# A change to a kernel

A Trainium2 kernel in Tile for eight cores. Each change is traced through the code before it is run; then its result is given, and at the end why.

## The inputs

From the reference program:

~~~python
D_MODEL = 1024
BATCH = 1
SEQ = 512
DEPTH = 2
N_BRANCH = 4
BRANCH_WIDTH = D_MODEL // N_BRANCH
HEAD_DIM = 64
NSA_HEADS = BRANCH_WIDTH // HEAD_DIM
NSA_CMP_LEN = 32
NSA_CMP_STRIDE = 16
NSA_CMP_HIDDEN = 2 * HEAD_DIM
NSA_SEL_LEN = 64
NSA_N_SEL = 16
NSA_WINDOW = 512
NSA_FORCE_BONUS = 1.0e4
POOL_WINDOWS = (2, 4, 8, 16)
POOL_GROUP = BRANCH_WIDTH // len(POOL_WINDOWS)
CONV_WIDTH = 3
FOX_HEADS = BRANCH_WIDTH // HEAD_DIM
ROPE_THETA = 500000.0
ROPE_DIM = HEAD_DIM // 4
Q_BLOCK = 128
NORM_EPS = 1e-6
MASK_VALUE = -1e30
IN_SPLITS = (
    NSA_HEADS * HEAD_DIM,
    6 * HEAD_DIM,
    3 * NSA_HEADS,
    BRANCH_WIDTH,
    3 * BRANCH_WIDTH,
    3 * BRANCH_WIDTH,
    FOX_HEADS,
    N_BRANCH * BRANCH_WIDTH,
    N_BRANCH * D_MODEL,
)
D_IN = sum(IN_SPLITS)
kernel_name = "hybrid_nsa_pool_conv_fox_parallel"
_drawn_inputs = setup_float32
def setup_float32(seed: int = 0) -> dict:
    key = jax.random.key(0)
    ks = jax.random.split(key, 20)
    f32 = jnp.float32
    nrm = lambda k, shape, scale: jax.random.normal(k, shape, f32) * scale
    cmp_in = NSA_CMP_LEN * HEAD_DIM
    return {
        "x": nrm(ks[0], (BATCH, SEQ, D_MODEL), 1.0),
        "norm_g": 1.0 + nrm(ks[1], (DEPTH, D_MODEL), 0.05),
        "w_in": nrm(ks[2], (DEPTH, D_MODEL, D_IN), D_MODEL ** -0.5),
        "fox_f_bias": 3.0 + nrm(ks[3], (DEPTH, FOX_HEADS), 0.5),
        "cmp_pos": nrm(ks[4], (DEPTH, 2, NSA_CMP_LEN, HEAD_DIM), 0.1),
        "cmp_w1": nrm(ks[5], (DEPTH, 2, cmp_in, NSA_CMP_HIDDEN), cmp_in ** -0.5),
        "cmp_b1": nrm(ks[6], (DEPTH, 2, NSA_CMP_HIDDEN), 0.02),
        "cmp_w2": nrm(ks[7], (DEPTH, 2, NSA_CMP_HIDDEN, HEAD_DIM), NSA_CMP_HIDDEN ** -0.5),
        "cmp_b2": nrm(ks[8], (DEPTH, 2, HEAD_DIM), 0.02),
        "pool_w": nrm(ks[9], (DEPTH, len(POOL_WINDOWS), POOL_GROUP, POOL_GROUP), POOL_GROUP ** -0.5),
        "pool_scale": 1.0 + nrm(ks[10], (DEPTH, BRANCH_WIDTH), 0.1),
        "conv_w": nrm(ks[11], (DEPTH, CONV_WIDTH, BRANCH_WIDTH), CONV_WIDTH ** -0.5),
        "w_branch": nrm(ks[12], (DEPTH, N_BRANCH, BRANCH_WIDTH, D_MODEL), BRANCH_WIDTH ** -0.5),
        "w_out": nrm(ks[13], (DEPTH, D_MODEL, D_MODEL), D_MODEL ** -0.5),
        "final_norm_g": 1.0 + nrm(ks[14], (D_MODEL,), 0.05),
    }
def setup_float32(seed=0):
    import zlib
    import numpy as np
    out = dict(_drawn_inputs(seed))
    spreads = {}
    factors = {'cmp_pos': 4.669, 'cmp_b1': 22.653, 'cmp_b2': 8.0}
    for name, (base, spread) in spreads.items():
        noise = np.random.default_rng([zlib.crc32(name.encode()), seed]).standard_normal(out[name].shape)
        drawn = base * np.exp(spread * noise) if base else spread * noise
        out[name] = __import__('jax').numpy.asarray(drawn.astype(out[name].dtype))
    for name, factor in factors.items():
        out[name] = (out[name] * factor).astype(out[name].dtype)
    return out
def setup_inputs():
    return {k: jnp.asarray(v).astype(jnp.bfloat16) for k, v in setup_float32(0).items()}
~~~

## The kernel

This version passes the check below. Parts that the changes do not touch are left out, as marked.

~~~python
import numpy as np
import ml_dtypes
import concourse.bass as bass
from concourse import mybir
DT = mybir.dt.bfloat16
F32 = mybir.dt.float32
AF = mybir.ActivationFunctionType
ALU = mybir.AluOpType
AX = mybir.AxisListType
GROUP = [list(range(8))]
EIGHT = ("core_a", "core_b", "hbm")
FOUR = ("core_a", "core_b")
DEPTH = 2
NEG = -1e30
EPS = 1e-6
BUDGET = 6.0
C_KV, C_G, C_POOL, C_CONV, C_FQ, C_FK, C_FV, C_FF, C_GATE, C_MERGE = (
    256, 640, 652, 908, 1676, 1932, 2188, 2444, 2448, 3472)
def input_shard_spec():
    return {
        "x": (None, EIGHT, None),
        "w_branch": (None, None, None, EIGHT),
        "conv_w": (None, None, EIGHT),
        "pool_scale": (None, EIGHT),
        "pool_w": (None, FOUR, None, "hbm"),
        "fox_f_bias": (None, ("core_b", "hbm")),
        "cmp_w1": (None, None, None, EIGHT),
        "cmp_b1": (None, None, EIGHT),
    }
def _tables():
    bf = ml_dtypes.bfloat16
    half, dim = 8, 64
    inv = 500000.0 ** (-np.arange(half, dtype=np.float32) / half)
    def cs(pos):
        ang = np.asarray(pos, np.float32)[None, :] * inv[:, None]
        c = np.ones((dim, len(pos)), np.float32)
        s = np.zeros((dim, len(pos)), np.float32)
        c[0:8] = np.cos(ang)
        c[8:16] = np.cos(ang)
        s[0:8] = np.sin(ang)
        s[8:16] = np.sin(ang)
        return c, s
    c, s = cs(np.arange(512))
    rope = np.stack([np.concatenate([c, c]), np.concatenate([s, s])], 1)
# ... lines 45 to 73 left out
    for wi, w in enumerate((2, 4, 8, 16)):
        for v in range(2):
            for tp in range(128):
                for t in range(144):
                    if tp <= t < tp + w:
                        band[wi, tp, v, t] = 1.0 / (min(t + 1, w) if v == 0 else w)
                    if t == tp:
                        band[wi, tp, v, t] -= 1.0
    scol = np.zeros((128, 1), np.float32)
    scol[65, 0] = -1.0
    return dict(
        rope=rope.astype(bf), ropeq=ropeq.reshape(256, 512).astype(bf), ropec=ropec.astype(bf),
        rot=rot128.astype(bf), rotdup=rotdup.astype(bf), mask=mask.reshape(256, 256).astype(bf),
        cmask=cmask.reshape(256, 64).astype(bf),
        band=band.reshape(512, 288).astype(bf),
        scol=scol, ident=np.eye(128, dtype=np.float32).astype(bf),
    )
def kernel(tc, ins, outs):
# ... lines 92 to 94 left out
    pid = nc.sync.partition_id()
    head = nc.sync.snap(pid % 4)
    par = nc.sync.snap(pid // 4)
    grp = nc.sync.snap(pid // 2)
    vpid = nc.vector.partition_id()
    vhead = nc.vector.snap(vpid % 4)
    vpar64 = nc.vector.snap((vpid // 4) * 64)
    mm_ = nc.tensor.matmul
    queue = []
    pace = {"on": False, "after": None}
    def wait_for(inst, other):
        tc.add_manual_dep(inst.ins, other.ins.name,
                          mybir.DependencyInfo(mybir.DependencyClass.Sync, mybir.DependencyReason.DATA),
                          reason="load pacing")
    def ld(out, in_, us=0.2):
        inst = nc.sync.dma_start(out=out, in_=in_)
        if pace["after"] is not None:
            wait_for(inst, pace["after"])
            pace["after"] = None
        if pace["on"]:
            ahead = us
            for prev, t in reversed(queue):
                ahead += t
                if ahead > BUDGET:
                    wait_for(inst, prev)
                    break
        queue.append((inst, us))
    with tc.manual_schedule(), tc.sbuf_pool(name="w", bufs=1) as wp, tc.sbuf_pool(name="a", bufs=1) as ap, \
            tc.sbuf_pool(name="t", bufs=1) as tp, \
            tc.psum_pool(name="pm", bufs=3) as pm, tc.psum_pool(name="psc", bufs=3) as psc, \
            tc.psum_pool(name="po", bufs=2) as po:
        def T(pool, shape, dt=DT, name=None, tag=None):
            return pool.tile(shape, dt, name=name, tag=tag or name)
        ones = T(wp, [128, 128], name="ones")
        nc.vector.memset(ones[:], 1.0)
        xin = T(wp, [64, 1024], name="xin")
        ld(out=xin[:], in_=ins["x"][0])
        ident = T(wp, [128, 128], name="ident")
        ld(out=ident[:], in_=tab["ident"][:, :])
        ngn = T(wp, [24, 128], name="ngn")
        nc.scalar.dma_start(out=ngn[0:16, :], in_=ins["norm_g"][:, :].rearrange("l (k p) -> (l k) p", p=128))
# ... lines 136 to 145 left out
        W = [dict() for _ in range(DEPTH)]
        def wcols(l, off, n):
            return ins["w_in"][l, :, bass.ds(off, n)].rearrange("(k p) c -> p k c", p=128)
        def load_kv(l):
            w = W[l]
            w["kv"] = T(wp, [128, 8, 384], name=f"wkv{l}")
            ld(out=w["kv"][:], in_=ins["w_in"][l, :, C_KV:C_KV + 384].rearrange("(k p) c -> p k c", p=128), us=2.4)
            if l == 0:
                ld(out=rot[:], in_=tab["rot"][:, :])
                ld(out=ropek[:], in_=tab["rope"][:, :, bass.ds(pid * 64, 64)])
        def load_p(l):
            w = W[l]
            w["2"] = T(wp, [128, 8, 128], name=f"w2{l}")
            wf = T(wp, [128, 8, 4], name=f"wf{l}")
            w["wf"] = wf
            ld(out=wf[:], in_=ins["w_in"][l, :, C_FF:C_FF + 4].rearrange("(k p) c -> p k c", p=128), us=0.45)
            ld(out=w["2"][:, :, 0:64], in_=wcols(l, head * 64 + C_FK, 64), us=0.73)
            ld(out=w["2"][:, :, 96:128], in_=wcols(l, pid * 32 + (C_CONV + 512), 32), us=0.45)
        def load_p4(l):
            w = W[l]
            w["4"] = T(wp, [128, 8, 128], name=f"w4{l}")
            ld(out=w["4"][:, :, 0:32], in_=wcols(l, pid * 32 + C_CONV, 32), us=0.45)
            ld(out=w["4"][:, :, 32:64], in_=wcols(l, pid * 32 + (C_CONV + 256), 32), us=0.45)
            ld(out=w["4"][:, :, 64:96], in_=wcols(l, pid * 32 + (C_GATE + 256), 32), us=0.45)
            ld(out=w["4"][:, :, 96:128], in_=wcols(l, pid * 32 + (C_GATE + 512), 32), us=0.45)
        def load_q(l):
            w = W[l]
            w["q"] = T(wp, [128, 8, 128], name=f"wq{l}")
            ld(out=w["q"][:, :, 0:64], in_=wcols(l, head * 64 + C_FQ, 64), us=0.73)
            ld(out=w["q"][:, :, 64:128], in_=wcols(l, head * 64, 64), us=0.73)
            if l == 0:
                ld(out=rotdup[:], in_=tab["rotdup"][:, :, :])
                ld(out=ropeq[:], in_=tab["ropeq"][bass.ds(par * 128, 128), :].rearrange("p (a f) -> p a f", a=2))
                ld(out=scol[:], in_=tab["scol"][:, :])
# ... lines 180 to 195 left out
        def load_c1(l):
            w = W[l]
            w["c1"] = c1
            for kv in range(2):
                ld(out=w["c1"][64 * kv:64 * kv + 64, :, 16 * kv:16 * kv + 16],
                   in_=ins["cmp_w1"][l, kv].rearrange("(o d) c -> d o c", d=64), us=0.9)
            w["ng"] = T(wp, [128, 8, 3], name=f"wng{l}")
            w["ngr"] = T(wp, [128, 8, 3, 4], name=f"wngr{l}")
            ld(out=w["ngr"][:].rearrange("p k b h -> p k (b h)"),
               in_=ins["w_in"][l, :, C_G:C_G + 12].rearrange("(k p) c -> p k c", p=128))
        def load_rest(l):
            w = W[l]
            w["tk"] = T(wp, [128, 8, 128], name=f"wtk{l}")
            ld(out=w["tk"][:, :, 0:64], in_=wcols(l, grp * 64 + C_POOL, 64), us=0.73)
            ld(out=w["tk"][:, :, 64:128], in_=wcols(l, head * 64 + C_FV, 64), us=0.73)
            if l == 0:
                ld(out=mask[:], in_=tab["mask"][bass.ds(par * 128, 128), :])
# ... lines 213 to 223 left out
        def load_m(l):
# ... lines 225 to 229 left out
                for s in range(2):
                    ld(out=bz[64 * s:64 * s + 64, j, s],
                       in_=ins["w_branch"][l, 3 * j].rearrange("(q g) c -> q g c", g=4))
            w["bp"] = T(wp, [128, 2, 2, 128], name=f"wbp{l}")
            for j in range(2):
                for g in range(2):
                    ld(out=w["bp"][:, j, g, :],
                       in_=ins["w_branch"][l, 1 + j].rearrange("(r g p) c -> g r p c", g=2, p=16)[g])
            w["o"] = T(wp, [128, 8, 1024], name=f"wo{l}")
            for q in range(4):
                ld(out=w["o"][:, 2 * q:2 * q + 2, :],
                   in_=ins["w_out"][l, 256 * q:256 * q + 256].rearrange("(k p) c -> p k c", p=128), us=1.55)
        def derive_a(l):
            w = W[l]
            nc.vector.tensor_copy(w["2"][:, :, 64:96], w["wf"][:, :, bass.ds(vhead, 1)].to_broadcast([128, 8, 32]))
            f = T(wp, [128, 8], F32, name=f"smallf{l}")
            w["f"] = f
            nc.vector.memset(f[:], 1.0)
            nc.vector.tensor_scalar(f[64:96, 1:2], w["small"][64:96, 4:5], -1.0, None, op0=ALU.mult)
        def derive_post(l):
            w = W[l]
            ppt = po.tile([128, 32], DT, name="ppt", tag="o")
            nc.tensor.transpose(ppt[:], w["posn"][:].rearrange("o v d -> o (v d)"), ident[0:32, 0:32])
            w["post"] = T(wp, [128, 32], name=f"post{l}")
            nc.vector.tensor_copy(w["post"][:], ppt[:])
        def derive_b(l):
            w = W[l]
            f, small = w["f"], w["small"]
            nc.vector.tensor_copy(f[0:32, 2:3], small[0:32, 5:6])
            w["pb"] = T(wp, [32, 2], F32, name=f"pb{l}")
            ppb = po.tile([32, 1], F32, name="ppb", tag="o")
            for o in range(32):
                mm_(ppb[:], lhsT=c1[:, o, :], rhs=w["post"][:, o:o + 1], start=(o == 0), stop=(o == 31))
            nc.vector.tensor_tensor(w["pb"][:, 0:1], ppb[:], f[0:32, 2:3], op=ALU.add)
            nc.vector.tensor_scalar(w["pb"][:, 1:2], w["pb"][:, 0:1], 0.5, None, op0=ALU.mult)
        def derive_d(l):
            w = W[l]
            f, small = w["f"], w["small"]
            nc.vector.tensor_scalar(f[64:96, 0:1], small[64:96, 0:1], 0.5, None, op0=ALU.mult)
            nc.vector.tensor_copy(f[0:64, 4:5], small[0:64, 6:7])
            cw = T(wp, [32, 3], F32, name=f"cw{l}")
            nc.vector.tensor_scalar(cw[:], small[0:32, 1:4], 0.5, None, op0=ALU.mult)
            for k in range(3):
                nc.vector.tensor_scalar(cd[0:32, k, 96:128], ident[0:32, 0:32], cw[:, k:k + 1], None, op0=ALU.mult)
            nc.vector.tensor_copy(w["ng"][:].unsqueeze(3), w["ngr"][:, :, :, bass.ds(vhead, 1)])
        wrm = T(wp, [128, 1], F32, name="wrm")
        nc.vector.memset(wrm[:], 0.0)
        idw = T(wp, [128, 2], name="idw")
        nc.vector.tensor_copy(idw[:, 0:1], ones[:, bass.ds(vhead, 1)])
        nc.vector.tensor_copy(idw[:, 1:2], ones[:, bass.ds(vpar64, 1)])
        c1 = T(wp, [128, 32, 32], name="wc1")
        nc.gpsimd.memset(c1[:], 0.0)
        load_kv(0)
        load_small(0, nc.gpsimd.dma_start)
        load_p(0)
        load_p4(0)
        load_q(0)
        load_c1(0)
        pw = T(wp, [128, 128], name="pw")
        nc.gpsimd.memset(pw[:], 0.0)
        load_rest(0)
        cd = T(wp, [128, 3, 128], name="cd")
        bz = T(wp, [128, 2, 2, 4, 128], name="wbz")
        qfa = T(ap, [128, 256], name="qfa")
        kfa = T(ap, [128, 512], name="kfa")
        qns = T(ap, [128, 256], name="qns")
        qnw = T(ap, [128, 256], name="qnw")
        up = T(ap, [128, 514], name="up")
        tkv = T(ap, [128, 4, 129], name="tkv")
        vsw = T(ap, [128, 4, 2, 65], name="vsw")
        kct = T(ap, [128, 32], name="kct")
        vc = T(ap, [128, 65], name="vc")
        Pc = T(ap, [128, 256], name="Pc")
        zero2 = T(ap, [128, 512], name="zero2")
        hT = [[T(ap, [128, 4, 512], name=f"hT{l}{a}") for a in range(2)] for l in range(DEPTH)]
        kvA = [T(ap, [128, 3, 512], name=f"kvA{l}") for l in range(DEPTH)]
        hidA = [T(ap, [128, 2, 32], name=f"hidA{l}") for l in range(DEPTH)]
        opA = [T(ap, [128, 4, 512], name=f"opA{l}") for l in range(DEPTH)]
        onA = [[T(ap, [128, 4, 256], name=f"onA{l}{j}") for j in range(2)] for l in range(DEPTH)]
        acA = [[T(ap, [128, 8, 64], name=f"acA{l}{j}") for j in range(2)] for l in range(DEPTH)]
        shared = [t[:] for ts in (hT[0], hT[1], kvA, hidA, opA, onA[0], onA[1], acA[0], acA[1]) for t in ts]
        with tc.collective(replica_groups=GROUP, shared_outs=shared, sems=20) as cc:
            sems = list(cc.sems)
            def bcast(dst_tile, dst, src, **pat):
                sem = sems.pop(0)
                inc = cc.remote_dma_broadcast_einops(dst, src, remote_sem=sem, **pat)
                cc.wait_inc(sem, inc, acquire=[dst_tile[:]])
            def dummy(n):
                d = psc.tile([128, 128], F32, name="dum", tag="s")
                for _ in range(n):
                    mm_(d[:], lhsT=ones[:], rhs=ones[:], start=True, stop=True)
            def act_set(fn):
                d = T(tp, [128, 1], F32, name="warm")
                nc.scalar.activation(d[:], wrm[:], fn)
            act_set(AF.Sqrt)
            dummy(16)
            xT = T(ap, [128, 8, 64], F32, name="xT0")
            px = psc.tile([128, 8, 64], DT, name="px", tag="s")
            for k in range(8):
                nc.tensor.transpose(px[:, k, :], xin[:, k * 128:(k + 1) * 128], ident[0:64, 0:64])
            png_ = po.tile([128, 24], DT, name="pngt", tag="o")
            nc.tensor.transpose(png_[:], ngn[:], ident[0:24, 0:24])
            ng = T(wp, [128, 3, 8], F32, name="ng")
            nc.vector.tensor_copy(ng[:].rearrange("p l k -> p (l k)"), png_[:])
            epsc = T(wp, [128, 1], F32, name="epsc")
            nc.vector.memset(epsc[:], EPS)
            sq = None
            def square(xT, lo, hi):
                nc.scalar.activation(sq[:, lo:hi], xT[:, lo:hi], AF.Square)
            def norm(xT, gi, name, emit):
                if gi:
                    dummy(10)
                ps = psc.tile([128, 64], F32, name="pss", tag="s")
                for k in range(8):
                    mm_(ps[:], lhsT=ones[:], rhs=sq[:, k, :], start=(k == 0), stop=(k == 7))
                dummy(20 if gi else 14)
                xg = T(tp, [128, 8, 64], F32, name="xg")
                nc.vector.tensor_tensor(xg[:], xT[:], ng[:, gi, :].unsqueeze(2).to_broadcast([128, 8, 64]), op=ALU.mult)
                ms = T(tp, [128, 64], F32, name="ms")
                nc.scalar.activation(ms[:], ps[:], AF.Sqrt, bias=epsc[:], scale=1.0 / 1024)
                rs = T(tp, [128, 64], F32, name="rs")
                nc.vector.reciprocal(rs[:], ms[:])
                h = T(ap, [128, 8, 64], name=name)
                for a in range(2):
                    pace["h"] = nc.vector.tensor_tensor(h[:, 4 * a:4 * a + 4], xg[:, 4 * a:4 * a + 4],
                                                        rs[:].unsqueeze(1).to_broadcast([128, 4, 64]), op=ALU.mult)
                    emit(a, h[:, 4 * a:4 * a + 4])
                return h
            sq = T(tp, [128, 8, 64], name="sq")
            square(px, 0, 8)
            nc.vector.tensor_copy(xT[:], px[:])
            for l in range(DEPTH):
                w = W[l]
                h = norm(xT, l, f"hown{l}", lambda a, s: bcast(
                    hT[l][a], hT[l][a][:].rearrange("p k (r f) -> p k r f", r=8), s, repeat="R p k f -> S p k R f"))
                act_set(AF.Softplus)
                pkv = psc.tile([128, 3, 64], F32, name="pkv", tag="s")
                for m in (1, 2, 0):
                    for k in range(8):
                        mm_(pkv[:, m, :], lhsT=w["kv"][:, k, 128 * m:128 * m + 128], rhs=h[:, k, :],
                            start=(k == 0), stop=(k == 7))
                kvo = T(tp, [128, 3, 64], name="kvo")
                kvs = T(tp, [64, 2, 64], name="kvs")
                nc.vector.tensor_copy(kvs[:], pkv[0:64, 1:3, :])
                nc.scalar.copy(kvo[:, 0, :], pkv[:, 0, :])
                nc.scalar.copy(kvo[0:64, 2, :], pkv[64:128, 1, :])
                nc.scalar.copy(kvo[64:128, 2, :], pkv[64:128, 2, :])
                derive_post(l)
                prot = psc.tile([64, 2, 64], F32, name="prot", tag="s")
                mm_(prot[:].rearrange("p a f -> p (a f)"), lhsT=rot[0:64, 0:64],
                    rhs=kvs[:].rearrange("p a f -> p (a f)"), start=True, stop=True)
                r1 = T(tp, [64, 2, 64], name="r1")
                nc.vector.tensor_tensor(r1[:], kvs[:], ropek[0:64, 0, :].unsqueeze(1).to_broadcast([64, 2, 64]), op=ALU.mult)
                r2 = T(tp, [64, 2, 64], name="r2")
                nc.vector.tensor_tensor(r2[:], prot[:], ropek[0:64, 1, :].unsqueeze(1).to_broadcast([64, 2, 64]), op=ALU.mult)
                for a in range(2):
                    nc.vector.tensor_tensor(kvo[64 * a:64 * a + 64, 1, :], r1[:, a], r2[:, a], op=ALU.add)
                bcast(kvA[l], kvA[l][:].rearrange("p a (r f) -> p a r f", r=8), kvo[:], repeat="R p a f -> S p a R f")
                derive_a(l)
                f = w["f"]
                if l == 1:
                    dummy(18)
                else:
                    dummy(14)
                if l == 0:
                    load_small(1, nc.gpsimd.dma_start)
                    nc.gpsimd.memset(bz[0:64, :, 1], 0.0)
                    nc.gpsimd.memset(bz[64:128, :, 0], 0.0)
                    nc.gpsimd.memset(cd[:], 0.0)
                    nc.vector.memset(qfa[64:128, :], 0.0)
                    nc.vector.memset(qfa[64:66, :], 1.0)
# ... lines 401 to 411 left out
                if l == 1:
                    pace["after"] = pace["h"]
                    load_q(1)
                    load_c1(1)
                    load_rest(1)
                    load_m(1)
                hq = T(ap, [128, 8, 4, 64], name=f"hq{l}", tag="hq")
                def hq_(k):
                    return hq[:, k].rearrange("p i f -> p (i f)")
                def hall(k):
                    return hT[l][k // 4][:, k % 4, :]
                def ptile(name, n):
                    return pm.tile([128, n], F32, name=name, tag="m")
                def pmm(p, wt, rhs, ks=range(8)):
                    for k in ks:
                        mm_(p[:], lhsT=wt(k), rhs=rhs(k), start=(k == 0), stop=(k == 7))
                def hqcopy(a):
                    nc.vector.tensor_copy(hq[:, 4 * a:4 * a + 4].rearrange("p k i f -> p (k i) f"),
                                          hT[l][a][:].rearrange("p k (i c) -> p (k i) c", c=128)[:, :, bass.ds(vpar64, 64)])
                tm = T(ap, [128, 4, 512], name="tm")
                def merge(i):
                    p = ptile("pmg", 512)
                    pmm(p, lambda k: w["m"][:, k, i, :], hall)
                    nc.scalar.activation(tm[:, i, :], p[:], AF.Tanh, scale=0.5)
                p2 = ptile("p2", 512)
                p4 = ptile("p4", 512)
                pmm(p2, lambda k: w["2"][:, k, :], hall, range(4))
                hqcopy(0)
                pmm(p4, lambda k: w["4"][:, k, :], hall, range(4))
                pmm(p2, lambda k: w["2"][:, k, :], hall, range(4, 8))
                hqcopy(1)
                fz = T(tp, [128, 2, 512], F32, name="fz")
                R = slice(64, 66)
                nc.scalar.activation(fz[R, 0], p2[R, :], AF.Softplus, bias=f[R, 1:2], scale=-1.0)
                act_set(AF.Exp)
                nc.scalar.copy(kfa[0:64, :], p2[0:64, :])
                pq = psc.tile([128, 256], F32, name="pq", tag="s")
                pmm(pq, lambda k: w["q"][:, k, :], hq_)
                qs = T(tp, [128, 256], name="qs")
                nc.vector.tensor_tensor_scan(fz[R, 1], fz[R, 0], zero2[R, :], 0.0, op0=ALU.add, op1=ALU.add)
                nc.vector.tensor_scalar(qs[:], pq[:], 0.125, None, op0=ALU.mult)
                chi = T(tp, [128, 512], name="chi")
                nc.vector.tensor_copy(chi[R], fz[R, 1])
                nc.vector.scalar_tensor_tensor(kfa[R], chi[R], scol[R, 0:1], fz[R, 1], op0=ALU.mult, op1=ALU.add)
                if l == 1:
                    derive_d(1)
                nc.scalar.mul(qfa[0:64, :], pq[0:64, :], 0.125)
                pmm(p4, lambda k: w["4"][:, k, :], hall, range(4, 8))
                if l == 1:
                    derive_b(1)
                kvf = kvA[l][:].rearrange("p a f -> p (a f)")
                phid = po.tile([32, 32], F32, name="phid", tag="o")
                for o in range(32) if l == 1 else ():
                    mm_(phid[:], lhsT=c1[:, o, :], rhs=kvf[:, o:o + 497:16], start=(o == 0), stop=(o == 31))
                pv = psc.tile([128, 4, 128], DT, name="pv", tag="s")
                for t in range(4):
                    nc.tensor.transpose(pv[:, t, :], kvA[l][:, 2, t * 128:(t + 1) * 128], ident[:])
                nc.scalar.copy(vsw[:, :, :, 0:64], pv[:].rearrange("p t (a f) -> p t a f", a=2))
                pqr = psc.tile([128, 2, 256], F32, name="pqr", tag="s")
                for a in range(2):
                    mm_(pqr[:, a, :], lhsT=rotdup[:, a, :], rhs=qs[:], start=True, stop=True)
                q1 = T(tp, [128, 2, 256], name="q1")
                nc.vector.tensor_tensor(q1[:], pqr[:], ropeq[:], op=ALU.mult)
                nc.vector.tensor_tensor(qns[0:64, :], q1[0:64, 0, :], q1[0:64, 1, :], op=ALU.add)
                nc.vector.tensor_tensor(qnw[64:128, :], q1[64:128, 0, :], q1[64:128, 1, :], op=ALU.add)
# ... lines 477 to 496 left out
                tg = T(tp, [128, 512], name="tg")
                nc.scalar.activation(tg[64:128, :], p4[64:128, :], AF.Tanh, scale=0.5)
                nc.vector.tensor_tensor(up[0:32, 2:514], p2[96:128, :], cx[0:32, :], op=ALU.mult)
                G = T(tp, [128, 512], name="G")
                nc.vector.scalar_tensor_tensor(G[64:128, :], tg[64:128, :], 1.0, p4[64:128, :], op0=ALU.add, op1=ALU.mult)
                def kn(a, b):
                    return kvA[l][:, 1, 128 * a:128 * b]
                def kf(a, b):
                    return kfa[:, 128 * a:128 * b]
                units = {"s": (qns, kn), "w": (qnw, kn), "f": (qfa, kf)}
                E = {}
                P = {}
                def scores(n, t, pool=psc, tag="s"):
                    q, kb = units[n]
                    wd = 256 * (t + 1)
                    sc = pool.tile([128, wd], F32, name="sc", tag=tag)
                    mm_(sc[:], lhsT=q[:, 128 * t:128 * t + 128], rhs=kb(0, 2 * (t + 1)), start=True, stop=False)
                    mm_(sc[:, wd - 256:wd], lhsT=ident[:], rhs=mask[:], start=False, stop=True)
                    mx = T(tp, [128, 1], F32, name=f"mx{n}{t}")
                    nc.vector.reduce_max(mx[:], sc[:], axis=AX.X, negate=True)
                    E[n, t] = T(tp, [128, wd], name=f"E{n}{t}")
                    nc.scalar.activation(E[n, t][:], sc[:], AF.Exp, bias=mx[:])
                def trans(n, t, eng):
                    nb = 2 * (t + 1)
                    pT = psc.tile([128, nb, 128], DT, name="pT", tag="s")
                    for b in range(nb):
                        nc.tensor.transpose(pT[:, b, :], E[n, t][:, 128 * b:128 * b + 128], ident[:])
                    P[n, t] = T(tp, [128, nb, 128], name=f"P{n}{t}")
                    (nc.scalar.copy if eng == "a" else nc.vector.tensor_copy)(P[n, t][:], pT[:])
                ptk = pm.tile([128, 4, 128], F32, name="ptk", tag="m")
                for t in range(4):
                    for k in range(8):
                        mm_(ptk[:, t, :], lhsT=hT[l][k // 4][:, k % 4, 128 * t:128 * t + 128], rhs=w["tk"][:, k, :],
                            start=(k == 0), stop=(k == 7))
                scores("s", 0)
                scores("w", 0)
                scores("s", 1)
                nc.scalar.copy(tkv[:, :, 0:128], ptk[:])
                pg = ptile("pg", 256)
                pmm(pg, lambda k: w["g"][:, k, :], hq_)
                scores("w", 1, pm, "m")
                png = po.tile([128, 2, 3], F32, name="png", tag="o")
                for t in range(2):
                    for k in range(8):
                        mm_(png[:, t, :], lhsT=hq_(k)[:, t * 128:(t + 1) * 128], rhs=w["ng"][:, k, :],
                            start=(k == 0), stop=(k == 7))
                sg = T(tp, [128, 2, 3], F32, name="sg")
                nc.scalar.activation(sg[:], png[:], AF.Tanh, scale=0.5)
                trans("s", 0, "a")
                scores("f", 0)
                scores("f", 1)
                tgn = T(tp, [128, 256], name="tgn")
                nc.scalar.activation(tgn[:], pg[:], AF.Tanh, scale=0.5)
                trans("w", 0, "v")
                pkv2 = po.tile([64, 4, 32], F32, name="pkv2", tag="o")
                pkc = pkv2[:, 0:2, :]
                pvc = pkv2[0:32, 2:4, :].rearrange("p a f -> p (a f)")
                mm_(pkc[:, 0, :], lhsT=w["c2"][:, 0, :], rhs=hidA[l][:, 0, :], start=True, stop=True)
                mm_(pvc, lhsT=hidA[l][:, 1, :], rhs=w["c2"][:, 1, :], start=True, stop=True)
                kcr = T(tp, [64, 31], name="kcr")
                nc.vector.tensor_scalar(kcr[:], pkc[:, 0, 0:31], 0.5, f[0:64, 4:5], op0=ALU.mult, op1=ALU.add)
                nc.vector.scalar_tensor_tensor(vc[0:31, 0:64], pkv2[0:31, 2:4, :].rearrange("p a f -> p (a f)"), 0.5, w["b2v"][:], op0=ALU.mult, op1=ALU.add)
                trans("s", 1, "a")
                ppl = pm.tile([128, 512], F32, name="ppl", tag="m")
# ... lines 561 to 577 left out
                ppc = pm.tile([128, 512], F32, name="ppc", tag="m")
# ... lines 579 to 583 left out
                scc = psc.tile([128, 2, 32], F32, name="scc", tag="s")
# ... lines 585 to 595 left out
                bcast(opA[l], opA[l][:].rearrange_multi_partition("(r p) g f -> r p g f", p=16),
                      opc[64:128, :].rearrange_multi_partition("(g p) f -> g p f", p=16),
                      repeat="R g p f -> S R p g f")
                def pvmm(dst, n, V, t):
                    nb = 2 * (t + 1)
                    for b in range(nb):
                        mm_(dst, lhsT=P[n, t][:, b, :], rhs=V(b), start=(b == 0), stop=(b == nb - 1))
                oT = [T(tp, [64, 256], name=f"oT{j}") for j in range(2)]
                ob = [T(tp, [128, 2, 64], name=f"ob{j}") for j in range(2)]
                def out_T(j):
                    ptr = po.tile([64, 256], DT, name="ptr", tag="o")
                    for t in range(2):
                        nc.tensor.transpose(ptr[:, t * 128:(t + 1) * 128], ob[j][:, t, :], ident[:])
                    nc.vector.scalar_tensor_tensor(oT[j][:], ptr[:], 0.5 if j else 0.25, Gn[64 * j:64 * j + 64, :],
                                                   op0=ALU.mult, op1=ALU.mult)
                    bcast(onA[l][j], onA[l][j][:].rearrange_multi_partition("(r p) g f -> r p g f", p=16),
                          oT[j][:].rearrange_multi_partition("(p g) f -> p g f", g=4),
                          repeat="R p g f -> S R p g f")
                pof = po.tile([128, 2, 65], F32, name="pof", tag="o")
                for t in range(2):
                    pvmm(pof[:, t, :], "f", lambda b: tkv[:, b, 64:129], t)
                pot = psc.tile([128, 2, 3, 65], F32, name="pot", tag="s")
# ... lines 618 to 620 left out
                pcT = psc.tile([32, 256], DT, name="pcT", tag="s")
# ... lines 622 to 640 left out
                nc.vector.tensor_tensor(o2[:], om[:, :, 0, :], om[:, :, 1, :], op=ALU.add)
                nc.vector.tensor_tensor(ob[0][:], o2[:], om[:, :, 2, :], op=ALU.add)
                pmm(pmg3, lambda k: w["m"][:, k, 3, :], hall, range(4, 8))
                nc.scalar.activation(tm[:, 3, :], pmg3[:], AF.Tanh, scale=0.5)
                merge(1)
                out_T(0)
                acc = [T(tp, [128, 512], name=f"ac{i}") for i in range(4)]
                def branch(i):
                    pb = ptile("pb", 512)
                    dst = acc[i]
                    if i in (1, 2):
                        for g in range(2):
                            mm_(pb[:], lhsT=w["bp"][:, i - 1, g, :], rhs=opA[l][:, 2 * (i - 1) + g, :],
                                start=(g == 0), stop=(g == 1))
                        nc.vector.scalar_tensor_tensor(dst[:], tm[:, i, :], 1.0, pb[:], op0=ALU.add, op1=ALU.mult)
                        return
                    j = i // 3
                    pbv = pb[:].rearrange("p (i s f) -> p s i f", s=2, f=64)
                    for s in range(2):
                        for g in range(4):
                            mm_(pbv[:, s], lhsT=bz[:, j, s, g, :], rhs=onA[l][j][:, g, :], start=(g == 0), stop=(g == 3))
                    nc.vector.scalar_tensor_tensor(dst[:], tm[:, i, :], 1.0, pb[:], op0=ALU.add, op1=ALU.mult)
                def exchange(buf, src):
                    bcast(buf, buf[:], src[:].rearrange("p (s f) -> p s f", s=8), rearrange="R p S f -> S p R f")
                branch(1)
                merge(2)
                branch(3)
                branch(2)
                nc.vector.tensor_tensor(acc[1][:], acc[1][:], acc[3][:], op=ALU.add)
                nc.vector.tensor_tensor(acc[1][:], acc[1][:], acc[2][:], op=ALU.add)
                exchange(acA[l][0], acc[1])
                merge(0)
                act_set(AF.Sqrt)
                tmv = tm[:, 0, :].rearrange("p (i s f) -> p s i f", s=2, f=64)
                dv = acc[0][:].rearrange("p (i s f) -> p s i f", s=2, f=64)
                for s in range(2):
                    pb = pm.tile([128, 4, 64], F32, name="pb", tag="m")
                    for g in range(4):
                        mm_(pb[:].rearrange("p i f -> p (i f)"), lhsT=bz[:, 0, s, g, :], rhs=onA[l][0][:, g, :],
                            start=(g == 0), stop=(g == 3))
                    pace["acc"] = nc.vector.scalar_tensor_tensor(dv[:, s], tmv[:, s], 1.0, pb[:], op0=ALU.add, op1=ALU.mult)
                exchange(acA[l][1], acc[0])
                if l == 0:
                    pace["after"] = pace["acc"]
                    load_p4(1)
                sq = T(tp, [128, 8, 64], name="sq")
                xn = T(ap, [128, 8, 64], F32, name=f"xT{l + 1}")
                parts = [(lo, hi, pm.tile([128, hi - lo, 64], F32, name="pwo", tag="m")) for lo, hi in ((0, 6), (6, 8))]
                def outproj(j, lo, hi, p):
                    for c in range(lo, hi):
                        for k in range(8):
                            mm_(p[:, c - lo, :], lhsT=w["o"][:, k, c * 128:(c + 1) * 128], rhs=acA[l][j][:, k, :],
                                start=(j == 0 and k == 0 and c == lo), stop=(j == 1 and k == 7), skip_group_check=True)
                for lo, hi, p in parts:
                    outproj(0, lo, hi, p)
                dummy(8)
                for lo, hi, p in parts:
                    outproj(1, lo, hi, p)
                    nc.vector.scalar_tensor_tensor(xn[:, lo:hi], p[:], 0.5, xT[:, lo:hi], op0=ALU.mult, op1=ALU.add)
                    square(xn, lo, hi)
                xT = xn
            def finish(a, hs):
                pf = psc.tile([128, 2, 128], DT, name="pf", tag="s")
                for k in range(4):
                    nc.tensor.transpose(pf[64 * (k // 2):64 * (k // 2) + 64, k % 2, :], hs[:, k, :], ident[:])
                fo = T(ap, [128, 256], name=f"fo{a}")
                (nc.scalar.copy if a == 0 else nc.vector.tensor_copy)(fo[:], pf[:].rearrange("p k f -> p (k f)"))
                dst = hT[0][a]
                fin = dst[:].rearrange("p k (x f) -> p (k x) f", x=2)
                bcast(dst, fin, fo[:], repeat="R p f -> S p R f")
                for b in range(2):
                    nc.sync.dma_start(
                        out=out[0].rearrange("(r p) c -> p r c", r=8)[:, :, 512 * a + 256 * b:512 * a + 256 * b + 256],
                        in_=fin[64 * b:64 * b + 64])
            norm(xT, 2, "hfin", finish)
~~~

## The check

Each version is built for the chip and then run in the instruction-level simulator with its race detector on. The run must end, and the outputs must be finite and agree with the reference within bounds. A version can fail by a data race, a semaphore race, a deadlock, NaN or inf, wrong values, a read of memory that it has not written, or a refusal by the build. The simulator fills memory that was never written with NaN and refuses most reads of bytes that still belong to an earlier tile. Tile gives a tile its slot at its first write; tiles of one tag take their slots in the order in which the code first writes them, while other ready work may be reordered; a deadlock over slots is found when the kernel is built.

## Change 1, to the kernel above

~~~diff
--- before.py
+++ after.py
@@ -14,6 +14,7 @@
 NEG = -1e30
 EPS = 1e-6
 BUDGET = 6.0
+PIECES = ((0, 2), (2, 4), (4, 8))
 C_KV, C_G, C_POOL, C_CONV, C_FQ, C_FK, C_FV, C_FF, C_GATE, C_MERGE = (
     256, 640, 652, 908, 1676, 1932, 2188, 2444, 2448, 3472)
 def input_shard_spec():
@@ -101,7 +102,7 @@
     vpar64 = nc.vector.snap((vpid // 4) * 64)
     mm_ = nc.tensor.matmul
     queue = []
-    pace = {"on": False, "after": None}
+    pace = {"on": False, "after": None, "budget": BUDGET}
     def wait_for(inst, other):
         tc.add_manual_dep(inst.ins, other.ins.name,
                           mybir.DependencyInfo(mybir.DependencyClass.Sync, mybir.DependencyReason.DATA),
@@ -115,7 +116,7 @@
             ahead = us
             for prev, t in reversed(queue):
                 ahead += t
-                if ahead > BUDGET:
+                if ahead > pace["budget"]:
                     wait_for(inst, prev)
                     break
         queue.append((inst, us))
@@ -236,6 +237,7 @@
                     ld(out=w["bp"][:, j, g, :],
                        in_=ins["w_branch"][l, 1 + j].rearrange("(r g p) c -> g r p c", g=2, p=16)[g])
             w["o"] = T(wp, [128, 8, 1024], name=f"wo{l}")
+            pace["budget"] = 4.0
             for q in range(4):
                 ld(out=w["o"][:, 2 * q:2 * q + 2, :],
                    in_=ins["w_out"][l, 256 * q:256 * q + 256].rearrange("(k p) c -> p k c", p=128), us=1.55)
@@ -301,14 +303,14 @@
         vc = T(ap, [128, 65], name="vc")
         Pc = T(ap, [128, 256], name="Pc")
         zero2 = T(ap, [128, 512], name="zero2")
-        hT = [[T(ap, [128, 4, 512], name=f"hT{l}{a}") for a in range(2)] for l in range(DEPTH)]
+        hT = [[T(ap, [128, hi - lo, 512], name=f"hT{l}{lo}") for lo, hi in PIECES] for l in range(DEPTH)]
         kvA = [T(ap, [128, 3, 512], name=f"kvA{l}") for l in range(DEPTH)]
         hidA = [T(ap, [128, 2, 32], name=f"hidA{l}") for l in range(DEPTH)]
         opA = [T(ap, [128, 4, 512], name=f"opA{l}") for l in range(DEPTH)]
         onA = [[T(ap, [128, 4, 256], name=f"onA{l}{j}") for j in range(2)] for l in range(DEPTH)]
         acA = [[T(ap, [128, 8, 64], name=f"acA{l}{j}") for j in range(2)] for l in range(DEPTH)]
         shared = [t[:] for ts in (hT[0], hT[1], kvA, hidA, opA, onA[0], onA[1], acA[0], acA[1]) for t in ts]
-        with tc.collective(replica_groups=GROUP, shared_outs=shared, sems=20) as cc:
+        with tc.collective(replica_groups=GROUP, shared_outs=shared, sems=22) as cc:
             sems = list(cc.sems)
             def bcast(dst_tile, dst, src, **pat):
                 sem = sems.pop(0)
@@ -321,7 +323,7 @@
             def act_set(fn):
                 d = T(tp, [128, 1], F32, name="warm")
                 nc.scalar.activation(d[:], wrm[:], fn)
-            act_set(AF.Sqrt)
+            act_set(AF.Softplus)
             dummy(16)
             xT = T(ap, [128, 8, 64], F32, name="xT0")
             px = psc.tile([128, 8, 64], DT, name="px", tag="s")
@@ -330,39 +332,41 @@
             png_ = po.tile([128, 24], DT, name="pngt", tag="o")
             nc.tensor.transpose(png_[:], ngn[:], ident[0:24, 0:24])
             ng = T(wp, [128, 3, 8], F32, name="ng")
-            nc.vector.tensor_copy(ng[:].rearrange("p l k -> p (l k)"), png_[:])
-            epsc = T(wp, [128, 1], F32, name="epsc")
-            nc.vector.memset(epsc[:], EPS)
+            nc.vector.tensor_scalar(ng[:].rearrange("p l k -> p (l k)"), png_[:], 32.0, None, op0=ALU.mult)
+            half = T(wp, [128, 64], F32, name="half")
+            nc.vector.memset(half[:], -0.5)
             sq = None
             def square(xT, lo, hi):
                 nc.scalar.activation(sq[:, lo:hi], xT[:, lo:hi], AF.Square)
-            def norm(xT, gi, name, emit):
-                if gi:
+            def inv_rms(out, ps):
+                n = out.shape[-1]
+                ms = T(tp, [128, n], F32, name=f"ms{n}")
+                nc.vector.tensor_scalar(ms[:], ps, 1024 * EPS, None, op0=ALU.add)
+                nc.gpsimd.tensor_tensor(out, ms[:], half[:, 0:n], op=ALU.pow)
+            def norm(xT, l):
+                if l:
                     dummy(10)
                 ps = psc.tile([128, 64], F32, name="pss", tag="s")
                 for k in range(8):
                     mm_(ps[:], lhsT=ones[:], rhs=sq[:, k, :], start=(k == 0), stop=(k == 7))
-                dummy(20 if gi else 14)
+                dummy(14)
                 xg = T(tp, [128, 8, 64], F32, name="xg")
-                nc.vector.tensor_tensor(xg[:], xT[:], ng[:, gi, :].unsqueeze(2).to_broadcast([128, 8, 64]), op=ALU.mult)
-                ms = T(tp, [128, 64], F32, name="ms")
-                nc.scalar.activation(ms[:], ps[:], AF.Sqrt, bias=epsc[:], scale=1.0 / 1024)
+                nc.vector.tensor_tensor(xg[:], xT[:], ng[:, l, :].unsqueeze(2).to_broadcast([128, 8, 64]), op=ALU.mult)
                 rs = T(tp, [128, 64], F32, name="rs")
-                nc.vector.reciprocal(rs[:], ms[:])
-                h = T(ap, [128, 8, 64], name=name)
-                for a in range(2):
-                    pace["h"] = nc.vector.tensor_tensor(h[:, 4 * a:4 * a + 4], xg[:, 4 * a:4 * a + 4],
-                                                        rs[:].unsqueeze(1).to_broadcast([128, 4, 64]), op=ALU.mult)
-                    emit(a, h[:, 4 * a:4 * a + 4])
+                inv_rms(rs[:], ps[:])
+                h = T(ap, [128, 8, 64], name=f"hown{l}")
+                for a, (lo, hi) in enumerate(PIECES):
+                    pace["h"] = nc.vector.tensor_tensor(h[:, lo:hi], xg[:, lo:hi],
+                                                        rs[:].unsqueeze(1).to_broadcast([128, hi - lo, 64]), op=ALU.mult)
+                    bcast(hT[l][a], hT[l][a][:].rearrange("p k (r f) -> p k r f", r=8), h[:, lo:hi],
+                          repeat="R p k f -> S p k R f")
                 return h
             sq = T(tp, [128, 8, 64], name="sq")
             square(px, 0, 8)
             nc.vector.tensor_copy(xT[:], px[:])
             for l in range(DEPTH):
                 w = W[l]
-                h = norm(xT, l, f"hown{l}", lambda a, s: bcast(
-                    hT[l][a], hT[l][a][:].rearrange("p k (r f) -> p k r f", r=8), s, repeat="R p k f -> S p k R f"))
-                act_set(AF.Softplus)
+                h = norm(xT, l)
                 pkv = psc.tile([128, 3, 64], F32, name="pkv", tag="s")
                 for m in (1, 2, 0):
                     for k in range(8):
@@ -419,14 +423,16 @@
                 def hq_(k):
                     return hq[:, k].rearrange("p i f -> p (i f)")
                 def hall(k):
-                    return hT[l][k // 4][:, k % 4, :]
+                    a = 0 if k < 2 else 1 if k < 4 else 2
+                    return hT[l][a][:, k - PIECES[a][0], :]
                 def ptile(name, n):
                     return pm.tile([128, n], F32, name=name, tag="m")
                 def pmm(p, wt, rhs, ks=range(8)):
                     for k in ks:
                         mm_(p[:], lhsT=wt(k), rhs=rhs(k), start=(k == 0), stop=(k == 7))
                 def hqcopy(a):
-                    nc.vector.tensor_copy(hq[:, 4 * a:4 * a + 4].rearrange("p k i f -> p (k i) f"),
+                    lo, hi = PIECES[a]
+                    nc.vector.tensor_copy(hq[:, lo:hi].rearrange("p k i f -> p (k i) f"),
                                           hT[l][a][:].rearrange("p k (i c) -> p (k i) c", c=128)[:, :, bass.ds(vpar64, 64)])
                 tm = T(ap, [128, 4, 512], name="tm")
                 def merge(i):
@@ -435,11 +441,14 @@
                     nc.scalar.activation(tm[:, i, :], p[:], AF.Tanh, scale=0.5)
                 p2 = ptile("p2", 512)
                 p4 = ptile("p4", 512)
-                pmm(p2, lambda k: w["2"][:, k, :], hall, range(4))
+                pmm(p2, lambda k: w["2"][:, k, :], hall, range(2))
+                pmm(p4, lambda k: w["4"][:, k, :], hall, range(2))
                 hqcopy(0)
-                pmm(p4, lambda k: w["4"][:, k, :], hall, range(4))
+                pmm(p2, lambda k: w["2"][:, k, :], hall, range(2, 4))
+                pmm(p4, lambda k: w["4"][:, k, :], hall, range(2, 4))
+                hqcopy(1)
                 pmm(p2, lambda k: w["2"][:, k, :], hall, range(4, 8))
-                hqcopy(1)
+                hqcopy(2)
                 fz = T(tp, [128, 2, 512], F32, name="fz")
                 R = slice(64, 66)
                 nc.scalar.activation(fz[R, 0], p2[R, :], AF.Softplus, bias=f[R, 1:2], scale=-1.0)
@@ -526,7 +535,7 @@
                 ptk = pm.tile([128, 4, 128], F32, name="ptk", tag="m")
                 for t in range(4):
                     for k in range(8):
-                        mm_(ptk[:, t, :], lhsT=hT[l][k // 4][:, k % 4, 128 * t:128 * t + 128], rhs=w["tk"][:, k, :],
+                        mm_(ptk[:, t, :], lhsT=hall(k)[:, 128 * t:128 * t + 128], rhs=w["tk"][:, k, :],
                             start=(k == 0), stop=(k == 7))
                 scores("s", 0)
                 scores("w", 0)
@@ -670,7 +679,8 @@
                 nc.vector.tensor_tensor(acc[1][:], acc[1][:], acc[2][:], op=ALU.add)
                 exchange(acA[l][0], acc[1])
                 merge(0)
-                act_set(AF.Sqrt)
+                if l + 1 < DEPTH:
+                    act_set(AF.Softplus)
                 tmv = tm[:, 0, :].rearrange("p (i s f) -> p s i f", s=2, f=64)
                 dv = acc[0][:].rearrange("p (i s f) -> p s i f", s=2, f=64)
                 for s in range(2):
@@ -694,22 +704,33 @@
                 for lo, hi, p in parts:
                     outproj(0, lo, hi, p)
                 dummy(8)
+                xb = T(ap, [128, 8, 64], name="xb")
                 for lo, hi, p in parts:
                     outproj(1, lo, hi, p)
                     nc.vector.scalar_tensor_tensor(xn[:, lo:hi], p[:], 0.5, xT[:, lo:hi], op0=ALU.mult, op1=ALU.add)
                     square(xn, lo, hi)
+                    if l + 1 == DEPTH:
+                        nc.vector.tensor_tensor(xb[:, lo:hi], xn[:, lo:hi],
+                                                ng[:, 2, lo:hi].unsqueeze(2).to_broadcast([128, hi - lo, 64]), op=ALU.mult)
                 xT = xn
-            def finish(a, hs):
-                pf = psc.tile([128, 2, 128], DT, name="pf", tag="s")
+            dummy(4)
+            psf = po.tile([128, 1], F32, name="psf", tag="o")
+            for b in range(2):
+                for k in range(8):
+                    mm_(psf[64 * b:64 * b + 64, :], lhsT=sq[:, k, :], rhs=ones[:, 0:1], start=(k == 0), stop=(k == 7))
+            pf = [psc.tile([128, 2, 128], DT, name="pf", tag="s") for a in range(2)]
+            for a in range(2):
                 for k in range(4):
-                    nc.tensor.transpose(pf[64 * (k // 2):64 * (k // 2) + 64, k % 2, :], hs[:, k, :], ident[:])
+                    nc.tensor.transpose(pf[a][64 * (k // 2):64 * (k // 2) + 64, k % 2, :], xb[:, 4 * a + k, :], ident[:])
+            rsF = T(tp, [128, 1], F32, name="rsF")
+            inv_rms(rsF[:], psf[:])
+            for a in range(2):
                 fo = T(ap, [128, 256], name=f"fo{a}")
-                (nc.scalar.copy if a == 0 else nc.vector.tensor_copy)(fo[:], pf[:].rearrange("p k f -> p (k f)"))
-                dst = hT[0][a]
+                nc.vector.tensor_scalar(fo[:], pf[a][:].rearrange("p k f -> p (k f)"), rsF[:], None, op0=ALU.mult)
+                dst = (hT[0][2], hT[1][2])[a]
                 fin = dst[:].rearrange("p k (x f) -> p (k x) f", x=2)
                 bcast(dst, fin, fo[:], repeat="R p f -> S p R f")
                 for b in range(2):
                     nc.sync.dma_start(
                         out=out[0].rearrange("(r p) c -> p r c", r=8)[:, :, 512 * a + 256 * b:512 * a + 256 * b + 256],
                         in_=fin[64 * b:64 * b + 64])
-            norm(xT, 2, "hfin", finish)
~~~

### Trace

1. The hunks in order:
   - `PIECES = ((0, 2), (2, 4), (4, 8))` is added.
   - `pace` gains "budget". `ld` compares with it, and `load_m` sets it to 4.0 before the `w_out` loads.
   - `hT[l]` becomes three tiles, [128,2,512], [128,2,512] and [128,4,512]. `sems` goes from 20 to 22.
   - The first `act_set` becomes Softplus.
   - `ng` is scaled by 32, `epsc` goes, and `half` [128,64] F32 arrives.
   - `inv_rms` uses a DVE add and a GpSimd `pow`. `norm` broadcasts three pieces.
   - `hall`, `hqcopy`, the p2/p4 order and `ptk` are re-indexed.
   - The late `act_set` is made conditional.
   - `xb`, `psf`, `pf` and `rsF` form a new tail whose destinations are `hT[0][2]` and `hT[1][2]`.

2. Pacing. For `w_out` pieces of 1.55, `ahead` starts at 1.55, the previous piece makes it 3.1, and the one before makes it 4.65 > 4.0. The load then waits for the DMA two back. Could this wait form a cycle? `queue` holds only loads already issued on `nc.sync`, so every edge points backwards in that queue. The budget stays 4.0 for later loads, where the same holds. Where `pace["on"]` is set is left out, and the direction of the edges does not depend on it.

3. Semaphore count. Each `bcast` pops one. Before, per layer: hT 2, kvA 1, opA 1, onA 2, acA 2, which is 8. hidA's call is in left-out lines and is taken as 1 because `hidA` is listed in `shared`, giving 9. Two layers give 18, and the tail's 2 make 20, matching the old constant. Now it is 10 per layer, 20, plus 2, making 22. `sems.pop(0)` never runs dry and no semaphore is reused.

4. Indices of hT. `hall(0)`: a=0, index 0. `hall(1)`: a=0, index 1. `hall(2)`: a=1, index 0. `hall(3)`: a=1, index 1. `hall(4)`: a=2, index 0. `hall(7)`: a=2, index 3. All lie inside their tiles.
   - `bcast` sends `h[:, lo:hi]` of [128,2,64], [128,2,64] and [128,4,64] into a view `p k r f` with equal k.
   - `hqcopy(1)` writes `hq[:, 2:4]` as [128, 8, 64] from [128, 8, 128] sliced to 64. `hqcopy(2)` has 16 rows on both sides.
   - All three copies precede `pmm(pq, ...)`, the first printed read of `hq`.
   - The names `hT00`, `hT02`, `hT04` are distinct and the total bytes are unchanged. A left-out user of `hT[l][k // 4]` cannot be excluded by sight.

5. The p2/p4 order. p2 takes k 0-1, p4 0-1, p2 2-3, p4 2-3, p2 4-7, and p4 4-7 later. `start=(k == 0)` occurs once per tile and `stop=(k == 7)` last. Could one start clear the other's bits? Each tile is 512 fp32, a full 2 KiB bank, and the Trainium skill's PSUM page confines the clearing to the bank written. The two groups are in two slots of `pm` and do not meet.

6. Norm arithmetic. Before: rs = (S/1024 + eps)^-0.5. Now: (S + 1024·eps)^-0.5, which is 1/32 of that. `ng` carries 32.0 for all three gains, so the products agree. Is `half` written before use? `nc.vector.memset(half[:], -0.5)` precedes `norm`, covering 64 columns; n is 64 or 1. S + 0.001024 is positive, so the power is finite.

7. Operands of `pow`. `nc.gpsimd.tensor_tensor(out, ms[:], half[:, 0:n], op=ALU.pow)` has three SBUF fp32 operands. The PSUM read is done by DVE: `nc.vector.tensor_scalar(ms[:], ps, ...)` has one PSUM input. The rule that GpSimd cannot touch PSUM is therefore kept. Whether `pow` itself is accepted there, the Trainium skill does not say; a residual risk stays open. The DVE→Pool→DVE chain through `ms` and `rs` gets its semaphores from tile tracking. Earlier Pool work (memsets, `load_small`) depends on nothing later in the same norm, so no loop arises.

8. Tables. Sqrt is gone from the printed code, so `act_set(AF.Sqrt)` has no purpose left. Removing the per-layer Softplus warm-up removes no ordering: `warm` is read by nothing printed. Table loads are placed when the kernel is built. Squares, Tanh and Exp keep their inputs.

9. `xb`. It is made each layer but written only when `l + 1 == DEPTH`. Does the unwritten layer-0 tile hold the only slot? A slot comes at the first write, so that tile takes none. In layer 1 the writes cover chunks 0:6 and 6:8, all 8, before the transposes read `xb[:, 4 * a + k, :]`, up to 7.

10. `psf`. lhsT `sq[:, k, :]` is [128,64] and rhs `ones[:, 0:1]` is [128,1], so the output is [64,1] at partitions 0 and 64. Token f receives the sum over 128 partitions and 8 chunks. Would the second group's `start` wipe the first? It clears quadrants 2-3 only, and the first group (quadrants 0-1) is already complete. All 128 rows are written before `inv_rms(rsF[:], psf[:])`. `square` has written both ranges of `sq` before that.

11. Tail layout. `pf[a]` row 64*(k//2)+f, block k%2, holds chunk 4a+k. The scalar at row p is rs of token p%64, the value in `rsF`. So `fo` is xn·gain·32·rs, as before, with one extra bf16 rounding in `xb`. PSUM slots: `dum` takes one `psc` slot and the two `pf` tiles two others; `psf` uses `po`. Earlier holders have had their last reads, so nothing blocks. The DVE read of bf16 PSUM with a [128,1] fp32 scalar is ordinary.

12. Final destinations. `hT[0][2]` and `hT[1][2]` are both [128,4,512], and `p (k x) f` gives [128,8,256]; `fin[64 * b:...]` fits the old store. The new hazard: a core may write a peer's `hT[1][2]` while the peer still reads layer-1 h.
   - The peer's last PE reader is `merge(0)`. Its Tanh feeds `tm[:, 0]`, which feeds `pace["acc"]`, which writes `acc[0]`, and `exchange(acA[1][1], acc[0])` follows.
   - Earlier PE reads finish first, since the Trainium skill's TensorE page states that matmuls complete in program order. `hqcopy(2)` feeds `hq` and so `qns`, then E, P, `ob` and finally `onA`, consumed by the same acc[0].
   - The writer needs every core's share of `acA[1][1]` in `outproj(1)` (all 8 blocks enter as the free dim of each k slice's source), then `xn`, `xb`, `pf`, `fo`. Every write therefore comes after all peers' reads.
   - Correction on the axes: `rearrange="R p S f -> S p R f"` puts sender R in the tile's second axis, so `acA[l][j][:, k, :]` for k 0..7 reads each of the eight senders. The conclusion holds.

13. Space. The printed changes amount to dropping `hfin` (1 KiB) and adding `xb` (1 KiB), with a few small tiles either way. The total cannot be formed and the growth is small.

14. Weighing. No printed line yields a fault. The riskiest new access is the remote write into `hT[1][2]`, closed by `outproj(1, lo, hi, p)` reading `acA[1][1]` from all senders, each sent after its `merge(0)`. What remains is acceptance of `pow` on GpSimd and any unseen use of the old hT indexing, both refusals by the build if they occur. The forecast is that the version passes.

Verdict before the run: it passes the check (chance of passing: 86 in 100).

### Result

The version passed the check.

## Why change 1 passed

A near version was refused by the build:

~~~text
AssertionError: tensor_scalar on nc.gpsimd: op0=add and op1=pow must each be one of bypass, add, subtract, mult, max, min, is_equal, is_gt, is_ge, is_le, is_lt, the Pool engine's TENSOR_SCALAR op set (neuron-cc: NCC_IXCG966 "Instruction engine check failed (Pool)"; a bit-vector op pair is a Vector-engine-only form there, NCC_IBIR766). not_equal and the bit-vector ops run on nc.vector.tensor_scalar; divide, pow, mod and abs_max on neither engine's tensor_scalar
~~~

From that version to this one:

~~~diff
--- before.py
+++ after.py
@@ -334,9 +334,14 @@
             ng = T(wp, [128, 3, 8], F32, name="ng")
             nc.vector.tensor_scalar(ng[:].rearrange("p l k -> p (l k)"), png_[:], 32.0, None, op0=ALU.mult)
+            half = T(wp, [128, 64], F32, name="half")
+            nc.vector.memset(half[:], -0.5)
             sq = None
             def square(xT, lo, hi):
                 nc.scalar.activation(sq[:, lo:hi], xT[:, lo:hi], AF.Square)
             def inv_rms(out, ps):
-                nc.gpsimd.tensor_scalar(out, ps, 1024 * EPS, -0.5, op0=ALU.add, op1=ALU.pow)
+                n = out.shape[-1]
+                ms = T(tp, [128, n], F32, name=f"ms{n}")
+                nc.vector.tensor_scalar(ms[:], ps, 1024 * EPS, None, op0=ALU.add)
+                nc.gpsimd.tensor_tensor(out, ms[:], half[:, 0:n], op=ALU.pow)
             def norm(xT, l):
                 if l:
~~~

The change could most easily have broken in `inv_rms`, the new inverse square root that replaces the Sqrt activation and the reciprocal. It is split over two engines. `nc.vector.tensor_scalar(ms[:], ps, 1024 * EPS, None, op0=ALU.add)` reads PSUM on the Vector engine, and `nc.gpsimd.tensor_tensor(out, ms[:], half[:, 0:n], op=ALU.pow)` then works on three SBUF fp32 operands, with `half` set to -0.5 before the first call.

The near version did both in one `nc.gpsimd.tensor_scalar(out, ps, 1024 * EPS, -0.5, op0=ALU.add, op1=ALU.pow)`. Its message names the pair `op0=add and op1=pow` and lists the ops allowed for the Pool engine's tensor_scalar; `pow` is not among them, and on neither engine's tensor_scalar. That rule comes from the message. A second rule, from the Trainium skill's PSUM page, also stood against that line: `ps` is a PSUM tile and GpSimd cannot access PSUM. The message does not mention it.

That the builder takes `pow` in a GpSimd `tensor_tensor` is shown only by this pass. The arithmetic agrees: `ng` carries 32.0, which offsets the missing division by 1024. The tail's reuse of `hT[1][2]` is held by `outproj(1, lo, hi, p)`, which needs every core's share of `acA[1][1]`.

The trace in hindsight. Step 7 decided it: it separated the PSUM read from the GpSimd operation and left only `pow` open. The pass settles that doubt for the build and the simulator; no run on a chip is shown.

Step 2 is false in "waits for the DMA two back". With 1.55 each, `ahead` runs 1.55, 3.1, 4.65; the loop breaks at the second earlier load, so that phrase is right for the later pieces, but the first two `w_out` pieces count the smaller loads before them. It is too general, and harmless.

Step 3 took hidA's broadcast from left-out lines; its totals 20 and 22 recount correctly. Step 4 left open an unseen `hT` user; the pass settles it. Step 12's parenthesis about the free dim is false, and the step's own correction replaces it: the index k of `acA[l][j][:, k, :]` selects the sender.

To carry over. When an operation moves to GpSimd, check that exact instruction form's op set and that no operand lies in PSUM; an op refused in `tensor_scalar` may still be accepted in `tensor_tensor`.
